# RWKV-7 style trunk layer: time mixing, pooling branch, gated per-layer embedding

A Trainium2 kernel in Tile, and a series of changes to it. Each change is traced through the code, then its result is given.

The kernel runs eight 128-channel blocks of a delta-rule recurrence over 512 tokens in eight chunks of 64, while the generators behind `pump` feed projection matmuls into the gaps. For each block `prepare_key`, `norm_key` and `scale_key` make the normalised key in `kk`, `prepare` and `scores` build the chunk operands, `invert` inverts triangular blocks held in `nb`, `gather` finishes the inverse, and `recur` walks the chunks. Block outputs are normalised by `scale`, then turned and gated by `finish` and `gate_out`, written to the DRAM tile `yd`, and later read by `load_y` for the output projection, which the final gate follows. Tiles of one tag share its slots, and tracked read and write dependencies give the semaphores between engines and DMAs. `issue_after` and `high_priority` only shape the order in which ready work issues.

## The inputs

The reference program's inputs, by name, type and shape:

~~~text
x: float32 [1, 512, 2048]
p: float32 [1, 1, 512, 256]
norm_g: float32 [1, 2048]
w_in: float32 [1, 2048, 6272]
mu: float32 [1, 3200]
w0: float32 [1, 1024]
w_up: float32 [1, 64, 1024]
a0: float32 [1, 1024]
a_up: float32 [1, 64, 1024]
v0: float32 [0, 1024]
v_down: float32 [0, 1024, 32]
v_up: float32 [0, 32, 1024]
k_k: float32 [1, 1024]
k_a: float32 [1, 1024]
r_k: float32 [1, 16, 64]
ln_w: float32 [1, 1024]
ln_b: float32 [1, 1024]
w_pool: float32 [1, 4, 256, 256]
pool_scale: float32 [1, 1024]
w_out: float32 [1, 2048, 2048]
w_ple: float32 [1, 256, 2048]
w_pg: float32 [1, 2048, 2048]
b_pg: float32 [1, 2048]
final_g: float32 [2048]
~~~

## The kernel

This version passes the check below. Parts that the changes do not touch are left out, as marked.

~~~python
import math
from contextlib import ExitStack
import concourse.bass as bass
import concourse.tile as tile
from concourse import mybir
from concourse.masks import make_identity
from concourse._compat import with_exitstack
F32 = mybir.dt.float32
F32R = mybir.dt.float32r
I32 = mybir.dt.int32
AF = mybir.ActivationFunctionType
ALU = mybir.AluOpType
P = 128
T = 512
D = 2048
KT = D // P
NT = T // P
DR = 1024
NJ = DR // P
LORA = 64
C = 64
NCH = T // C
DPLE = 256
WINDOWS = (2, 4, 8, 16)
O_R, O_K, O_V, O_L, O_G = 0, DR, 2 * DR, 3 * DR, 3 * DR + 128
O_U, O_GP = O_G + DR, O_G + 2 * DR
KAPPA = math.exp(-0.5)
CK = 4
@with_exitstack
def trunk_kernel(ctx: ExitStack, tc: tile.TileContext, x, p, norm_g, w_in, mu, w0, w_up, a0, a_up,
                 k_k, k_a, r_k, ln_w, ln_b, w_pool, pool_scale, w_out, w_ple, w_pg, b_pg, final_g, out):
    nc = tc.nc
    PSUM = bass.MemoryType.PSUM
    x, p, w_in, w_out, w_ple, w_pg = x[0], p[0, 0], w_in[0], w_out[0], w_ple[0], w_pg[0]
    out = out[0]
    cst = ctx.enter_context(tc.tile_pool(name="cst", bufs=1))
    dram = ctx.enter_context(tc.tile_pool(name="dram", bufs=2, space=bass.MemoryType.DRAM))
    wp = ctx.enter_context(tc.tile_pool(name="wp", bufs=4))
    hp = ctx.enter_context(tc.tile_pool(name="hp", bufs=1))
    s2 = ctx.enter_context(ExitStack())
    psA = s2.enter_context(tc.tile_pool(name="psA", bufs=2, space=PSUM))
    psM = s2.enter_context(tc.tile_pool(name="psM", bufs=3, space=PSUM))
    sx = ctx.enter_context(ExitStack())
    xp = sx.enter_context(tc.tile_pool(name="xp", bufs=4))
    psX = sx.enter_context(tc.tile_pool(name="psX", bufs=3, space=PSUM))
    xs = []
    def load_x(tt, parts):
        xt = xp.tile([P, D], F32, name=f"xt{tt}", tag="xt")
        w_ = D // parts
        for i in range(parts):
            nc.sync.dma_start(out=xt[:, i * w_:(i + 1) * w_], in_=x[tt * P:(tt + 1) * P, i * w_:(i + 1) * w_])
        xs.append(xt)
    load_x(0, 4)
    ngr = xp.tile([KT, P], F32, name="ngr", bufs=1)
    nc.sync.dma_start(out=ngr, in_=norm_g[0].rearrange("(r c) -> r c", c=P))
    load_x(1, 4)
    epsr = cst.tile([P, 1], F32, name="epsr")
    nc.gpsimd.memset(epsr, 1e-6)
    warm = cst.tile([P, 1], F32, name="warm")
    nc.scalar.activation(warm, epsr, AF.Sqrt)
    ident = cst.tile([P, P], F32, name="ident")
    make_identity(nc, ident)
    def keep_if(ap, pattern, cmp, base, mult, fill=0.0):
        nc.gpsimd.affine_select(out=ap, in_=ap, pattern=pattern, compare_op=cmp, fill=fill,
                                base=base, channel_multiplier=mult)
    blkf = xp.tile([P, P], F32, name="blkf", bufs=1)
# ... lines 67 to 69 left out
    blk = cst.tile([P, P], F32R, name="blk")
    nc.vector.tensor_copy(blk, blkf)
    seg = cst.tile([P, T], F32, name="seg")
    nc.gpsimd.memset(seg, 1.0)
    nc.gpsimd.memset(seg.rearrange("p (c t) -> p c t", t=C)[:, :, 0:1], 0.0)
    msk = cst.tile([P, 3, C], F32, name="msk")
# ... lines 76 to 80 left out
    i32 = cst.tile([P, 8, 32], F32, name="i32")
# ... lines 82 to 92 left out
    prow = xp.tile([nr, P], F32, name="prow", bufs=1)
    prm = cst.tile([P, nr], F32, name="prm")
    ngc = cst.tile([P, KT], F32, name="ngc")
    dprm = cst.tile([P, 25 + 9 * 8], F32, name="dprm")
    def pc(n_, i):
        return prm[:, col[n_] + i:col[n_] + i + 1]
    def dp(o, i):
        return dprm[:, o + i:o + i + 1]
    hhi = hp.tile([P, KT, T], F32R, name="hhi", tag="ahi")
    hlo = hp.tile([P, KT, T], F32R, name="hlo", tag="alo")
    def wsplit(src, kt, n, nm):
        raw = wp.tile([P, kt, n], F32, name=f"raw_{nm}", tag="raw")
        nc.sync.dma_start(out=raw, in_=src)
        hi = wp.tile([P, kt, n], F32R, name=f"whi_{nm}", tag="whi")
        lo = wp.tile([P, kt, n], F32R, name=f"wlo_{nm}", tag="wlo")
        nc.scalar.copy(hi, raw)
        nc.vector.tensor_tensor(lo, raw, hi.bitcast(F32), ALU.subtract)
        return hi, lo
    def split(hi, lo, src):
        c_ = nc.scalar.copy(hi, src)
        nc.vector.tensor_tensor(lo, src, hi.bitcast(F32), ALU.subtract)
        return c_
    def rsqrt(y, v, t):
        nc.vector.tensor_scalar(y.bitcast(I32), v.bitcast(I32), -0.5, float(0x5F3759DF), ALU.mult, ALU.add)
        nc.vector.tensor_scalar(v, v, -0.5, None, ALU.mult)
        for _ in range(3):
            if v.shape[-1] * v.shape[1] == 1:
                nc.vector.scalar_tensor_tensor(t, y, v, y, ALU.mult, ALU.mult)
            else:
                nc.vector.tensor_tensor(t, y, v, ALU.mult)
                nc.vector.tensor_tensor(t, t, y, ALU.mult)
            nc.vector.scalar_tensor_tensor(y, t, 1.5, y, ALU.add, ALU.mult)
    pin = [False]
    def mm(*a, **k):
        i = nc.tensor.matmul(*a, **k)
        return tc.keep_in_program_order(i) if pin[0] else i
    def tr(*a):
        i = nc.tensor.transpose(*a)
        return tc.keep_in_program_order(i) if pin[0] else i
    def mm3(ps, wh, wl, xh, xl, first, last):
        mm(ps, wh, xh, start=first, stop=False)
        mm(ps, wh, xl, start=False, stop=False)
        return mm(ps, wl, xh, start=False, stop=last)
    plan, ready = [], {}
    def plan_cols(c0, nm):
        for c in range(KT // CK):
            plan.append((nm, c, w_in[c * CK * P:(c + 1) * CK * P, c0:c0 + P].rearrange("(k p) n -> p k n", p=P), CK, P))
    def chunk(nm, c, ahead=2):
        while (nm, c) not in ready or ahead > 0:
            if (nm, c) in ready:
                ahead -= 1
            if not plan:
                break
            n_, c_, src, kt, w_ = plan.pop(0)
            if (n_, c_) not in ready:
                ready[n_, c_] = wsplit(src, kt, w_, f"{n_}_{c_}")
        return ready.pop((nm, c))
    yd = dram.tile([KT, P, T], F32, name="yd", bufs=1)
    LORD = (2, "l", "l", "l", "l", 3)
# ... lines 152 to 154 left out
    EC = 512
# ... lines 156 to 164 left out
    pled = dram.tile([T, D], F32, name="pled", bufs=1)
# ... lines 166 to 185 left out
    def load_l():
        n_, c_, src, kt, w_ = plan.pop(0)
        raw = wp.tile([P, kt, w_], F32, name=f"raw_{n_}_{c_}", tag="raw")
        nc.sync.dma_start(out=raw, in_=src)
        lraw.append(raw)
# ... lines 191 to 198 left out
    WPOS, SPOS = (5, 7, 9, 11), (5, 10)
    def stats(tt, parts=2):
        w_ = D // parts
        ss = xp.tile([P, parts], F32, name=f"ss{tt}", tag="ss")
        for i in range(parts):
            cs = slice(i * w_, (i + 1) * w_)
            junk = xp.tile([P, w_], F32, name=f"junk{tt}_{i}", tag=f"junk{i % 2}", bufs=2)
# ... lines 206 to 210 left out
        rs = xp.tile([P, 1], F32, name=f"rs{tt}", tag="rs")
# ... lines 212 to 221 left out
    pt = psM.tile([P, T], F32, name="pt_prm", tag="m")
# ... lines 223 to 225 left out
    zl = psA.tile([P, T], F32, name="zl", tag="acc")
    def half(hf):
        return slice(256 * hf, 256 * hf + 256)
    def xt_half(hf, d):
        hc = half(hf)
        pt = (psM, psX)[d % 2].tile([P, T], F32, name=f"pt_h{hf}_{d}", tag="mx"[d % 2])
        for i in range(2):
            src = xs[2 * hf + i][:, d * P:(d + 1) * P]
            nc.tensor.transpose(pt[:, i * P:(i + 1) * P], src, ident)
        nc.scalar.activation(hhi[:, d, hc], pt[:, 0:256], AF.Copy, scale=ngc[:, d:d + 1])
        nc.vector.scalar_tensor_tensor(hlo[:, d, hc], pt[:, 0:256], ngc[:, d:d + 1], hhi[:, d, hc].bitcast(F32),
                                       ALU.mult, ALU.subtract)
    def z_half(hf, d):
        hc = half(hf)
        wh, wl = wl_[d // CK]
        mm3(zl[:, hc], wh[:, d % CK, :], wl[:, d % CK, :], hhi[:, d, hc], hlo[:, d, hc], d == 0, d == KT - 1)
    wl_ = []
    for d in range(KT):
        xt_half(0, d)
        if d in WPOS:
            c = len(wl_)
            wh = wp.tile([P, CK, P], F32R, name=f"whi_l_{c}", tag="whi")
            wl = wp.tile([P, CK, P], F32R, name=f"wlo_l_{c}", tag="wlo")
# ... lines 249 to 257 left out
    pt = psM.tile([P, T], F32, name="pt_prm", tag="m")
# ... lines 259 to 262 left out
    for g, win in enumerate(WINDOWS):
        t_ = cst.tile([P, win], F32, name=f"rc{g}")
# ... lines 265 to 267 left out
    def derived(o, n_, cnt, m_, a_):
        nc.vector.tensor_scalar(dprm[:, o:o + cnt], prm[:, col[n_]:col[n_] + cnt], m_, a_, ALU.mult, ALU.add)
# ... lines 270 to 280 left out
    pp = spp.enter_context(tc.tile_pool(name="pp", bufs=2))
    s2a = ctx.enter_context(ExitStack())
    rw = s2a.enter_context(tc.tile_pool(name="rw", bufs=1))
    psS = s2a.enter_context(tc.tile_pool(name="psS", bufs=1, space=PSUM))
    psY = s2a.enter_context(tc.tile_pool(name="psY", bufs=2, space=PSUM))
    pin[0] = True
    wab = {}
    def load_ab(j):
        jc = slice(j * P, (j + 1) * P)
        w2 = []
        for nm, src in (("u", w_up), ("a", a_up)):
            raw = rw.tile([P, P], F32, name=f"{nm}r{j}", tag=f"l{nm}r")
            for h in range(2):
                nc.scalar.dma_start(out=raw[64 * h:64 * h + 64, :], in_=src[0, :, jc])
            w2.append((raw, rw.tile([P, P], F32R, name=f"{nm}s{j}", tag=f"l{nm}s")))
        wab[j] = w2
    load_ab(0)
    sbd = [rw.tile([P, P], F32, name=f"sbd{i}") for i in range(2)]
    zsp = [rw.tile([P, P], F32, name=f"zs{i}") for i in range(2)]
    uaz = [rw.tile([P, P], F32R, name=f"uaz{i}") for i in range(2)]
# ... lines 301 to 304 left out
    def shifted(ps, dst, mi):
        nc.scalar.activation(dst, ps, AF.Copy, scale=dp(0, mi))
        nc.vector.scalar_tensor_tensor(dst[:, 1:T], ps[:, 0:T - 1], pc("mu", mi), dst[:, 1:T], ALU.mult, ALU.add)
    def silu2(ps, dst):
        nc.scalar.activation(dst, ps, AF.Tanh, scale=0.5)
        nc.vector.scalar_tensor_tensor(dst, dst, 1.0, ps, ALU.add, ALU.mult)
    la = rw.tile([P, T], F32, name="la", tag="t", bufs=4)
    shifted(zl, la, 24)
    nc.scalar.activation(la[0:64, :], la[0:64, :], AF.Tanh)
    lal = rw.tile([P, T], F32R, name="lal")
    hh = []
    for nm, rows in (("u", slice(0, 64)), ("a", slice(64, 128))):
        dup = rw.tile([P, T], F32, name=f"dup_{nm}", tag="t", bufs=4)
        for h in range(2):
            nc.scalar.dma_start(out=dup[64 * h:64 * h + 64, :], in_=la[rows, :])
        t_ = rw.tile([P, T], F32R, name=f"{nm}hh")
# ... lines 321 to 326 left out
    def zcols(ps, nm):
        for c in range(KT // CK):
            wh, wl = chunk(nm, c)
            for k in range(CK):
                kk = c * CK + k
                mm3(ps, wh[:, k, :], wl[:, k, :], hhi[:, kk, :], hlo[:, kk, :], kk == 0, kk == KT - 1)
                place[0] = 3 * (kk + 1)
                yield 3
    def pool_unit(n):
        g, i = n // 4, n % 2
        win = WINDOWS[g]
        ps = psA.tile([P, T], F32, name=f"zb{n}", tag="acc")
        yield from zcols(ps, f"b{n}")
        if n % 4 < 2:
            u_ = pp.tile([P, T], F32, name=f"u{n}", tag="u")
# ... lines 342 to 344 left out
            while w_ < win:
                n_ = pp.tile([P, T], F32, name=f"sw{n}_{w_}", tag="sw")
# ... lines 347 to 351 left out
            if i == 0:
                dhl[g] = (pp.tile([P, 2, T], F32R, name=f"dh{g}", tag="dh", bufs=1),
                          pp.tile([P, 2, T], F32R, name=f"dl{g}", tag="dl", bufs=1))
# ... lines 355 to 358 left out
        sgp = pp.tile([P, T], F32, name=f"sgp{n}", tag="sgp", bufs=1)
        silu2(ps, sgp)
        pq = psM.tile([P, T], F32, name=f"pp{n}", tag="m")
# ... lines 362 to 369 left out
    def embed_unit(ec):
        ws = [chunk(f"e{ec}_{k}", 0) for k in range(2)]
        for tt in range(NT):
            ts_ = slice(tt * P, (tt + 1) * P)
            pq = (psA, psM)[tt % 2].tile([P, EC], F32, name=f"pple{ec}_{tt}", tag=("acc", "m")[tt % 2])
# ... lines 375 to 382 left out
            t_ = pp.tile([P, EC], F32, name=f"ple{ec}_{tt}", tag=("u", "sw")[tt % 2])
# ... lines 384 to 386 left out
    def stream():
        for kind, nm, j in jobs:
# ... lines 389 to 394 left out
            if kind == "p":
                for k in range(2):
                    pt = psM.tile([P, T], F32, name=f"ppt{k}", tag="m")
                    for tt in range(NT):
                        tr(pt[:, tt * P:(tt + 1) * P], pn[0][:, tt, k * P:(k + 1) * P], ident)
                    a_ = rw.tile([P, T], F32R, name=f"phi{k}", tag=("sk", "sr")[k], bufs=2)
                    b_ = rw.tile([P, T], F32R, name=f"plo{k}", tag=("sv", "sg")[k], bufs=2)
                    split(a_, b_, pt)
                    phl.append((a_, b_))
                yield 3
                continue
            ps = psA.tile([P, T], F32, name=f"z{nm}{j}", tag="acc")
            yield from zcols(ps, f"{nm}{j}")
            t_ = rw.tile([P, T], F32, name=f"s{nm}{j}", tag=f"s{nm}", bufs=2)
# ... lines 409 to 415 left out
    def pump(n):
        debt[0] += n
        while debt[0] > 0:
            c = next(big, None)
            if c is None:
                debt[0] = 0
                return
            debt[0] -= c
    def pump_to(n):
        debt[0] += n
        unit, half = sum(HC), HC[2]
        off = (place[0] + debt[0]) % unit
        debt[0] += min((-off, half - off, unit - off), key=abs)
        pump(0)
    def need(nm, j):
        while (nm, j) not in zt:
            if next(big, None) is None:
                assert (nm, j) in zt
        return zt[nm, j]
    pws, kks, nrs, read = {}, {}, {}, []
    H1, H2, H3, H4, H5, HE = 6, 12, 20, 8, 13, 40
    def decay_and_rate(j):
        (ur, us), (ar_, as_) = wab.pop(j)
        for raw, st, z_, lo, hi in ((ur, us, uaz[0], slice(64, 128), slice(0, 64)),
                                    (ar_, as_, uaz[1], slice(0, 64), slice(64, 128))):
            nc.scalar.copy(st, raw)
            nc.scalar.copy(z_[hi, :], raw[hi, :])
            nc.vector.tensor_tensor(st[lo, :], raw[lo, :], st[lo, :].bitcast(F32), ALU.subtract)
        ps = psM.tile([P, T], F32, name=f"pu{j}", tag="m")
        mm(ps, us, uhh, start=True, stop=False)
        mm(ps, uaz[0], lal, start=False, stop=True)
        sig = rw.tile([P, T], F32, name=f"sig{j}", tag="t", bufs=4)
        nc.scalar.activation(sig, ps, AF.Tanh, scale=0.5, bias=dp(81, j))
        nc.vector.tensor_scalar(sig, sig, 0.5, 0.5, ALU.mult, ALU.add)
        nc.vector.tensor_tensor_scan(sig, seg, sig, 0.0, ALU.mult, ALU.add)
        pw = rw.tile([P, NCH, C + 1], F32, name=f"pw{j}", tag="pw", bufs=2)
        ipw = rw.tile([P, NCH, C], F32, name=f"ipw{j}", tag="ipw")
        nc.gpsimd.memset(pw[:, :, 0:1], 1.0)
        sig3 = sig.rearrange("p (c t) -> p c t", t=C)
        nc.scalar.activation(pw[:, :, 1:C + 1], sig3, AF.Exp, scale=-KAPPA)
        nc.scalar.activation(ipw, sig3, AF.Exp, scale=KAPPA)
        ps = psM.tile([P, T], F32, name=f"pa{j}", tag="m")
        mm(ps, as_, ahh, start=True, stop=False)
        mm(ps, uaz[1], lal, start=False, stop=True)
        tha = rw.tile([P, T], F32, name=f"tha{j}", tag="tha")
        nc.scalar.activation(tha, ps, AF.Tanh, scale=0.5, bias=dp(25, j))
        pws[j] = (pw, ipw, tha)
    st_ = {}
    def prepare_key(j):
        k_ = need("k", j)
        kk = rw.tile([P, T], F32, name=f"kk{j}", tag="kk")
        nc.scalar.activation(kk, k_, AF.Square, scale=pc("k_k", j))
        kqh = rw.tile([P, T], F32R, name=f"kqh{j}", tag="t", bufs=4)
        kql = rw.tile([P, T], F32R, name=f"kql{j}", tag="t", bufs=4)
        split(kqh, kql, kk)
        kks[j] = (kk, kqh, kql)
    def norm_key(j):
        kk, kqh, kql = kks[j]
        ps = psM.tile([P, T], F32, name=f"pss{j}", tag="m")
        mm(ps, blk, kqh, start=True, stop=False)
        mm(ps, blk, kql, start=False, stop=True)
        if j == 0:
            nc.vector.tensor_scalar(kk, ps, 1e-24, None, ALU.max)
            nc.vector.reciprocal(kk, kk)
            return
        nc.scalar.copy(kk, ps)
        nrd = dram.tile([2, T], F32, name=f"nrd{j}", tag="nrd")
        nc.sync.dma_start(out=nrd, in_=kk[0::64, :])
        nr = rw.tile([P, 8], F32, name=f"nr{j}", tag="nr")
        nc.sync.dma_start(out=nr, in_=nrd.rearrange("h (p e) -> (h p) e", e=8))
        nrs[j] = nr
    def spread_norm(j):
        nr, kk = nrs.pop(j), kks[j][0]
        nc.vector.tensor_scalar(nr, nr, 1e-24, None, ALU.max)
        nc.vector.reciprocal(nr, nr)
        ird = dram.tile([2, T], F32, name=f"ird{j}", tag="ird")
        nc.sync.dma_start(out=ird.rearrange("h (p e) -> (h p) e", e=8), in_=nr)
        for h in range(2):
            nc.sync.dma_start(out=kk[64 * h:64 * h + 64], in_=ird[h:h + 1].to_broadcast([64, T]))
    def scale_key(j):
        k_, kk = need("k", j), kks[j][0]
        nc.vector.scalar_tensor_tensor(kk, k_, pc("k_k", j), kk, ALU.mult, ALU.mult)
        kks[j] = kk
    def prepare(j):
        k_, r_, v_ = need("k", j), need("r", j), need("v", j)
        pw, ipw, tha = pws.pop(j)
        kk = kks.pop(j)
        if j + 1 < NJ:
            load_ab(j + 1)
        ar = rw.tile([P, NCH // 2, 4, C], F32, name=f"ar{j}", tag="ar", bufs=2)
        bk = rw.tile([P, NCH // 2, 4, C], F32, name=f"bk{j}", tag="bk")
        k4 = kk.rearrange("p (q c t) -> p q c t", c=2, t=C)
        pw4 = pw.rearrange("p (q c) t -> p q c t", c=2)
        i4 = ipw.rearrange("p (q c) t -> p q c t", c=2)
        kp = rw.tile([P, T], F32, name=f"kp{j}", tag="kp")
        nc.vector.tensor_scalar(kp, tha, dp(33, j), dp(41, j), ALU.mult, ALU.add)
        nc.vector.tensor_tensor(kp, kp, k_, ALU.mult)
        nc.vector.tensor_scalar(tha, tha, 0.5, 0.5, ALU.mult, ALU.add)
        nc.vector.tensor_tensor(ar[:, :, 0::3, :], r_.rearrange("p (q c t) -> p q c t", c=2, t=C),
                                pw4[:, :, :, 1:C + 1], ALU.mult)
        nc.vector.tensor_tensor(bk[:, :, 0::3, :], kp.rearrange("p (q c t) -> p q c t", c=2, t=C), i4, ALU.mult)
        nc.vector.scalar_tensor_tensor(ar[:, :, 1:3, :], k_.rearrange("p (q c t) -> p q c t", c=2, t=C), dp(89, j),
                                       pw4[:, :, :, 0:C], ALU.mult, ALU.mult)
        nc.vector.tensor_tensor(kk, kk, tha, ALU.mult)
        made = nc.vector.tensor_tensor(bk[:, :, 1:3, :], k4, i4, ALU.mult)
        with tc.issue_after(made.ins):
            nc.vector.scalar_tensor_tensor(kp, r_, dp(49, j), kp, ALU.mult, ALU.mult)
            if gates:
                gates.pop()()
        kph = rw.tile([P, T], F32R, name=f"kph{j}", tag="t", bufs=4)
        kpl = rw.tile([P, T], F32R, name=f"kpl{j}", tag="t", bufs=4)
        split(kph, kpl, kp)
        bkd = dram.tile([P, NCH * P], F32, name=f"bkd{j}", tag="bkd")
        nc.sync.dma_start(out=bkd, in_=bk.rearrange("p q s c -> p (q s c)"))
        st_[j] = dict(pw=pw, ar=ar, bk=bk, bkd=bkd, v_=v_, kp=(kph, kpl))
    bkn = rw.tile([P, NCH, P], F32, name="bkn")
    def turn_key(j, hf):
        cs = slice(4 * hf, 4 * hf + 4)
        nc.vector.transpose(bkn[:, cs, :].rearrange("p c (b k) -> p (c b) k", k=32),
                            st_[j]["bg"][:, cs, :, :].rearrange("p c b k -> p (c b) k"))
    def scores(j):
        ar, bk, v_ = (st_[j][n_] for n_ in ("ar", "bk", "v_"))
        kph, kpl = st_[j].pop("kp")
        mt = rw.tile([P, 2, 8, 2, C], F32, name=f"mt{j}", tag="mt", bufs=2)
        pm = [[psM.tile([P, T], F32, name=f"pm{j}_{par}0", tag="m"),
               psY.tile([P, T], F32, name=f"pm{j}_{par}1", tag="y")] for par in range(2)]
# ... lines 542 to 552 left out
        ps = psM.tile([P, T], F32, name=f"pbo{j}", tag="m")
        mm(ps, blk, kph, start=True, stop=False)
        mm(ps, blk, kpl, start=False, stop=True)
        bv = rw.tile([P, T], F32, name=f"bv{j}", tag="bv", bufs=2)
        nc.vector.tensor_tensor(bv, ps, v_, ALU.mult)
        nd = dram.tile([2, 2, 8, 32, 32], F32, name=f"nd{j}", tag="nd")
        for par in range(2):
            pb = 64 * (1 - par)
            for b in range(2):
                rows = slice(pb + 32 * b, pb + 32 * b + 32)
                nc.sync.dma_start(out=nd[par, b].rearrange("u r c -> r u c"),
                                  in_=mt[rows, par, :, 1 - par, 32 * b:32 * b + 32])
        nb = []
        for i in range(2):
            t_ = rw.tile([P, 16, 32], F32, name=f"n32{j}_{i}", tag=("kk", "kp")[i])
            n_ = nc.sync.dma_start(out=t_, in_=nd[:, :, :, 16 * i:16 * i + 16, :].rearrange(
                "a b u r c -> (a b u) r c").unsqueeze(0).to_broadcast([4, 32, 16, 32]))
            nb.append(t_)
        bg = rw.tile([P, NCH, 4, 32], F32, name=f"bg{j}", tag="bk")
        with tc.issue_after(n_.ins):
            for q in range(4):
                nc.sync.dma_start(out=bg[32 * q:32 * q + 32],
                                  in_=st_[j]["bkd"].rearrange("(b k) (c q i) -> q k c b i", b=4, q=4, i=32)[q])
        st_[j].update(mt=mt, nb=nb, bv=bv, bg=bg)
    def invert(j):
        nb = st_[j].pop("nb")
        xw = rw.tile([P, 8, 32], F32, name=f"xw{j}", tag="xw")
        tm = rw.tile([P, 8, 32], F32, name=f"tm{j}", tag="tm")
        for s in range(31):
            n_, w_ = s // 4 + 1, 31 - s
            xin = i32 if s == 0 else xw
            nc.vector.tensor_tensor(tm[:, 0:n_, 0:w_], xin[:, 0:n_, s:s + 1].to_broadcast([P, n_, w_]),
                                    nb[s // 16][:, s % 16:s % 16 + 1, s + 1:32].to_broadcast([P, n_, w_]), ALU.mult)
            if s == 0:
                nc.gpsimd.tensor_copy(xw, i32)
            nc.vector.tensor_tensor(xw[:, 0:n_, s + 1:32], xw[:, 0:n_, s + 1:32], tm[:, 0:n_, 0:w_], ALU.add)
            yield
        xd = dram.tile([2, 2, 8, 8, 4, 32], F32, name=f"xd{j}", tag="xd")
        for q in range(4):
            nc.sync.dma_start(out=xd[:, :, :, :, q, :].rearrange("a b u i c -> (a b u) i c"),
                              in_=xw[32 * q:32 * q + 32])
        x1 = rw.tile([P, 8, C], F32, name=f"x1{j}", tag="x1", bufs=2)
        nc.gpsimd.memset(x1, 0.0)
        for par in range(2):
            pb = 64 * (1 - par)
            for b in range(2):
                read.append(nc.sync.dma_start(out=x1[pb + 32 * b:pb + 32 * b + 32, :, 32 * b:32 * b + 32],
                                              in_=xd[par, b].rearrange("u i q c -> (i q) u c")))
        st_[j]["x1"] = x1
    def gather(j):
        d = st_[j]
        v_, mt = d.pop("v_"), d["mt"]
        if j + 1 < NJ:
            if j == 0:
                prepare_key(1)
            decay_and_rate(j + 1)
        uv = rw.tile([P, NCH, P], F32, name=f"uv{j}", tag="uv")
        ps = psY.tile([P, T], F32, name=f"pv{j}", tag="y")
        for tt in range(NT):
            tr(ps[:, tt * P:(tt + 1) * P], v_[:, tt * P:(tt + 1) * P], ident)
        pv = ps.rearrange("p (t c) -> p t c", c=P)
        nc.scalar.copy(uv[0:64, 0::2, :], pv[0:64])
        nc.scalar.copy(uv[64:128, 1::2, :], pv[64:128])
        if j == 0:
            turn_key(0, 0)
# ... lines 618 to 620 left out
        if j == 0:
            norm_key(1)
        if j + 1 < NJ:
            with tc.issue_after(read[-1].ins):
                spread_norm(j + 1)
        pump(H5)
        pump(HX)
        x1 = d["x1"]
        def units(fn):
            for u in range(8):
                for par in range(2):
                    fn(u, par, 64 * (1 - par))
        y1 = rw.tile([P, 8, 32], F32, name=f"y1{j}", tag="tm")
        yt = [nc.vector.transpose(y1[pb:pb + 32], x1[pb:pb + 32, :, 0:32]) for pb in (0, 64)]
        with tc.issue_after(yt[0].ins), tc.issue_after(yt[1].ins):
            if normed:
                normed.pop()()
            if j + 1 < NJ:
                scale_key(j + 1)
        ps3 = psM.tile([P, 8, 32], F32, name=f"pq2{j}", tag="m")
        units(lambda u, par, pb: mm(ps3[pb + 32:pb + 64, u, :],
                                                  mt[pb:pb + 32, par, u, 1 - par, 32:64],
                                                  y1[pb:pb + 32, u, :], start=True, stop=True,
                                                  tile_position=(pb, pb + 32)))
        q2t = rw.tile([P, 8, 32], F32, name=f"q2{j}", tag="xw")
        with tc.high_priority(offset=HP):
            for pb in (0, 64):
                nc.scalar.copy(q2t[pb + 32:pb + 64], ps3[pb + 32:pb + 64])
        psv = psM.tile([P, 8, C], F32, name=f"pmv{j}", tag="m")
        units(lambda u, par, pb: mm(psv[pb:pb + 64, u, :], mt[64 - pb:128 - pb, par, u, 1 - par, :],
                                    uv[64 - pb:128 - pb, 2 * (u // 2) + par, 64 * (u % 2):64 * (u % 2) + 64],
                                    start=True, stop=True))
        ps4 = psM.tile([P, 8, 32], F32, name=f"px2{j}", tag="m")
        units(lambda u, par, pb: mm(ps4[pb:pb + 32, u, :], q2t[pb + 32:pb + 64, u, :],
                                                  x1[pb + 32:pb + 64, u, 32:64], start=True, stop=True,
                                                  tile_position=(pb + 32, pb)))
        for pb in (0, 64):
            nc.scalar.copy(x1[pb:pb + 32, :, 32:64], ps4[pb:pb + 32])
        mv = rw.tile([P, 4, P], F32, name=f"mv{j}", tag="mv")
        nc.scalar.copy(zsp[0][64:128, :].rearrange("p (h t) -> p h t", h=2), psv[64:128, 0:2, :])
        nc.scalar.copy(mv.rearrange("p q (h t) -> p (q h) t", h=2), psv)
        d["mv"] = mv
        pump(H1)
        if pending:
            gates.append(pending.pop()())
        pump(H1)
    def recur(j, work, between):
        d = st_.pop(j)
        pw, ar, mt, bv, uv, mv, x1 = (d[n_] for n_ in ("pw", "ar", "mt", "bv", "uv", "mv", "x1"))
        hop = [0]
        HC1, HC2, HC3 = HC
        lead = [None]
        def step():
            hop[0] += 1
            if hop[0] > HS:
                with tc.issue_after(lead[0].ins):
                    for _ in range(HN):
                        next(work, None)
        ysb = rw.tile([P, NT, P], F32, name=f"ysb{j}", tag="t", bufs=4)
        pys = {}
        for ch in range(NCH):
            par, q = ch % 2, ch // 2
            pb = 64 * (1 - par)
            cur, nxt = sbd[ch % 2], sbd[(ch + 1) % 2]
            pcc = pw[:, ch, C:C + 1]
            sl = slice((ch % 4) * P, (ch % 4 + 1) * P)
            if ch % 4 == 0:
                pys[ch // 4] = psY.tile([P, T], F32, name=f"py{j}_{ch}", tag="y")
            py = pys[ch // 4]
            zs = zsp[par]
            if ch > 0:
                mm(py[:, sl], ar[:, q, 2 * par:2 * par + 2, :], cur, start=ch in (1, 4), stop=True,
                                 skip_group_check=True)
                with tc.high_priority(offset=HP):
                    lead[0] = nc.vector.tensor_tensor(zs[pb:pb + 64], py[pb:pb + 64, sl], mv[pb:pb + 64, q, :],
                                                      ALU.add)
                step()
                pump(HC1)
            if ch == NCH - 1 and j + 1 < NJ:
                with tc.issue_after(lead[0].ins):
                    turn_key(j + 1, 0)
                    turn_key(j + 1, 1)
            psu = psS.tile([P, T], F32, name=f"pu{j}_{ch}", tag="s")
            mm(psu[:, 0:P], x1[:, 2 * q:2 * q + 2, :], zs, start=True, stop=True)
            for h in range(2):
                hc = slice(64 * h, 64 * h + 64)
                with tc.high_priority(offset=HP):
                    nc.scalar.copy(uv[pb:pb + 64, ch, hc], psu[hc, hc])
            step()
            pump(HC2)
            if j + 2 < NJ and ch == 5:
                norm_key(j + 2)
            if ch < NCH - 1:
                pss = psS.tile([P, T], F32, name=f"ps{j}_{ch}", tag="s")
                mm(pss[:, 0:P], bkn[:, ch, :], uv[:, ch, :], start=True, stop=True)
                for h in range(2):
                    hc = slice(64 * h, 64 * h + 64)
                    with tc.high_priority(offset=HP):
                        if ch == 0:
                            lead[0] = nc.vector.tensor_scalar(nxt[hc, hc], pss[hc, hc], pcc[hc], None, ALU.mult)
                        else:
                            lead[0] = nc.vector.scalar_tensor_tensor(nxt[hc, hc], pss[hc, hc], pcc[hc], s0p[hc, :],
                                                                     ALU.mult, ALU.add)
                s0p = rw.tile([P, C], F32, name=f"s0p{j}_{ch}", tag="s0p", bufs=2)
                pcn = pw[:, ch + 1, C:C + 1]
                if ch < NCH - 2:
                    for h in range(2):
                        hc = slice(64 * h, 64 * h + 64)
                        nc.gpsimd.tensor_scalar(s0p[hc, :], nxt[hc, hc], pcn[hc], None, ALU.mult)
            if ch == NCH - 1:
                for c0 in range(0, NCH, 4):
                    py = pys[c0 // 4]
# ... lines 733 to 741 left out
                    for pr in range(2):
                        yr = slice(64 * pr, 64 * pr + 64)
                        nc.scalar.copy(ysb[yr, c0 // 2:c0 // 2 + 2, :], py4[yr, pr::2, :])
            step()
            if j + 2 < NJ and ch == 4:
                prepare_key(j + 2)
            if ch == 0:
                between()
            else:
# ... lines 751 to 753 left out
        st = rw.tile([P, 8, 6], F32, name=f"st{j}", tag="st")
        mvr = rw.tile([P, 8, 2], F32, name=f"mvr{j}", tag="mvr")
        y8 = ysb.rearrange("p q (h c) -> p (q h) c", h=2)
        for i in range(8):
            nc.vector.bn_stats(st[:, i, :], y8[:, i, :])
        for i in range(8):
            nc.vector.bn_aggr(mvr[:, i, :], st[:, i, :])
        rs8 = rw.tile([P, 8, 1], F32, name=f"rs8{j}", tag="rs8")
        ve8 = rw.tile([P, 8, 1], F32, name=f"ve8{j}", tag="ve8")
        nc.vector.tensor_scalar(ve8, mvr[:, :, 1:2], 64e-5, None, ALU.add)
        nt8 = rw.tile([P, 8, 1], F32, name=f"nt8{j}", tag="nt8")
        rsqrt(rs8, ve8, nt8)
        def scale():
            for i in range(8):
                last = nc.vector.tensor_scalar(y8[:, i, :], y8[:, i, :], mvr[:, i, 0:1], rs8[:, i, :],
                                               ALU.subtract, ALU.mult)
            return last
        if j + 1 < NJ:
            normed.append(scale)
        else:
            scale()
        def finish():
            sg = need("g", j)
            ps = psM.tile([P, T], F32, name=f"pyt{j}", tag="m")
            for tt in range(NT):
                tr(ps[:, tt * P:(tt + 1) * P], ysb[:, tt, :], ident)
            yo = rw.tile([P, T], F32, name=f"yo{j}", tag="t", bufs=4)
            nc.scalar.activation(yo, ps, AF.Identity, scale=dp(57, j), bias=dp(65, j))
            def gate_out():
                nc.vector.tensor_tensor(yo, yo, bv, ALU.add)
                nc.vector.tensor_tensor(yo, yo, sg, ALU.mult)
                nc.scalar.dma_start(out=yd[j], in_=yo)
            return gate_out
        pending.append(finish)
    HC, HT, HX = (6, 9, 9), 130, 13
    HS, HN = 5, 2
    HP = 1000
    pending, normed, gates = [], [], []
    need("k", 0)
    need("r", 0)
    prepare_key(0)
    decay_and_rate(0)
    norm_key(0)
    scale_key(0)
    prepare(0)
    pump(H3)
# ... lines 800 to 805 left out
    for j in range(NJ):
        def between():
            pump(H3 if j + 1 < NJ else HC[2])
            if j + 1 < NJ:
                scores(j + 1)
                pump_to(H2)
        if j + 1 == NJ:
            pn.append(rw.tile([P, NT, DPLE], F32, name="pn", tag="ar", bufs=2))
            for h in range(2):
                nc.scalar.dma_start(out=pn[0][:, 2 * h:2 * h + 2, :],
                                    in_=p[256 * h:256 * h + 256, :].rearrange("(t p) q -> p t q", p=P))
        if j + 1 < NJ:
            prepare(j + 1)
        elif gates:
            gates.pop()()
        recur(j, invert(j + 1) if j + 1 < NJ else iter(()), between)
        if j + 1 < NJ:
            gather(j + 1)
    pump(HE)
    pending.pop()()()
    s2a.close()
    psB = ctx.enter_context(tc.tile_pool(name="psB", bufs=3, space=PSUM))
    lp = ctx.enter_context(tc.tile_pool(name="lp", bufs=1))
    sy = ctx.enter_context(ExitStack())
    ymp = sy.enter_context(tc.tile_pool(name="ymp", bufs=1))
    yhi = ymp.tile([P, KT, T], F32R, name="yhi")
    ylo = ymp.tile([P, KT, T], F32R, name="ylo")
    AHEAD = 6
    def load_y(k):
        t_ = ymp.tile([P, T], F32, name=f"yin{k}", tag="yin", bufs=AHEAD)
        nc.scalar.dma_start(out=t_, in_=yd[k])
        split(yhi[:, k, :], ylo[:, k, :], t_)
# ... lines 838 to 841 left out
    x2hi = hp.tile([P, KT, T], F32R, name="x2hi", tag="ahi")
    x2lo = hp.tile([P, KT, T], F32R, name="x2lo", tag="alo")
    x2d = dram.tile([T, D], F32, name="x2d", bufs=1)
    KEEP, LATE = 8, 4
    TP = 40
    nacc = [0]
    def acc_tile(nm):
        nacc[0] += 1
        pool, tag = (psB, "accb") if nacc[0] % 5 in (1, 2, 3) else (psA, "acc")
        return pool.tile([P, EC], F32, name=nm, tag=tag)
    def proj(w, hi_, lo_, ec, nm, ks=range(KT), tts=range(NT), keep=None, aside=None):
        acc = {tt: acc_tile(f"acc_{nm}{ec}_{tt}") for tt in tts}
        for i, k in enumerate(ks):
            src = w[k * P:(k + 1) * P, ec * EC:(ec + 1) * EC].unsqueeze(1)
            if nm == "o" and ec == 0 and i + AHEAD < KT:
                load_y(ks[i + AHEAD])
            if (f"{nm}{ec}_{k}", 0) in ready:
                wh, wl = ready.pop((f"{nm}{ec}_{k}", 0))
            elif nm == "o" and ec == 0 and i < 4:
                wh, wl = chunk(f"{nm}{ec}_{k}", 0)
            elif keep is None or LATE <= i < KT - KEEP:
                wh, wl = wsplit(src, 1, EC, f"{nm}{ec}_{k}")
            else:
                raw = wp.tile([P, 1, EC], F32, name=f"raw_{nm}{ec}_{k}", tag="raw")
                nc.sync.dma_start(out=raw, in_=src)
                if i < 2:
                    if i == 0:
                        two = [pp.tile([P, 2, EC], F32R, name=f"{g}k", tag=g, bufs=1) for g in ("dh", "dl")]
                    wh, wl = (g[:, i:i + 1, :] for g in two)
                else:
                    own = i < KT - 4
                    wh, wl = ((kp_ if own else wp).tile([P, 1, EC], F32R, name=f"{g}k{k}",
# ... lines 874 to 889 left out
    def recall(ec, pool):
        ples[ec] = []
        for tt in range(NT):
            t_ = pool.tile([P, EC], F32, name=f"pler{ec}_{tt}", tag="ple", bufs=4)
            nc.scalar.dma_start(out=t_, in_=pled[tt * P:(tt + 1) * P, ec * EC:(ec + 1) * EC])
            ples[ec].append(t_)
    for ec in range(D // EC):
# ... lines 897 to 899 left out
        for tt in range(NT):
            rows = slice(tt * P, (tt + 1) * P)
            t_ = pp.tile([P, EC], F32, name=f"x2_{ec}_{tt}", tag=("u", "sw")[tt // 2])
# ... lines 903 to 906 left out
        def turn(ec=ec, x2=x2):
            for i in range(EC // P):
                pt = psM.tile([P, T], F32, name=f"px2_{ec}_{i}", tag="m")
                for tt in range(NT):
                    nc.tensor.transpose(pt[:, tt * P:(tt + 1) * P], x2[tt][:, i * P:(i + 1) * P], ident)
                hi = split(x2hi[:, 4 * ec + i, :], x2lo[:, 4 * ec + i, :], pt)
            return hi
# ... lines 914 to 916 left out
    with tc.tile_pool(name="fp", bufs=2) as fp, tc.tile_pool(name="kp_", bufs=1) as kp_:
        x3 = [fp.tile([P, D], F32, name=f"x3_{tt}", bufs=1) for tt in range(NT)]
        ssq = [fp.tile([P, D // EC + 1], F32, name=f"ssq{tt}", bufs=1) for tt in range(NT)]
        LAST = D // EC - 1
        WIDE, ENDS = 256, 6
        kept = {}
        def vectors(ec):
            es = slice(ec * EC, (ec + 1) * EC)
            bB = fp.tile([P, EC], F32, name=f"bB{ec}", tag="bB")
            nc.scalar.dma_start(out=bB, in_=b_pg[0:1, es].to_broadcast([P, EC]))
            gB = fp.tile([P, EC], F32, name=f"gB{ec}", tag="gB")
            nc.scalar.dma_start(out=gB, in_=final_g[es].unsqueeze(0).to_broadcast([P, EC]))
            return bB, gB
        sq = [None]
        def behind(i, of):
            tc.add_manual_dep(i.ins, of.ins.name, mybir.DependencyInfo(mybir.DependencyClass.NoSync,
                                                                       mybir.DependencyReason.DATA))
        def gate(acc, ec, tt, cs, part, begun=None):
# ... lines 935 to 941 left out
            else:
                all_ = (lp if ec == LAST else fp).tile([P, EC], F32, name=f"gt{ec}_{tt}", **(
# ... lines 944 to 962 left out
        def mean(tt, parts):
            rs = fp.tile([P, 1], F32, name=f"frs{tt}", tag="frs")
            nc.vector.tensor_reduce(rs, ssq[tt][:, 0:parts], mybir.AxisListType.X, ALU.add)
            nc.vector.tensor_scalar(rs, rs, 1.0 / D, 1e-6, ALU.mult, ALU.add)
            return rs
        def root(tt, rs):
            if tt < NT - 1:
                sq[0] = nc.scalar.activation(rs, rs, AF.Sqrt)
            else:
                nc.scalar.activation(rs, ssq[tt][:, LAST + 1:LAST + 2], AF.Sqrt, bias=rs, scale=1.0 / D)
            if tt < NT - 1:
                with tc.issue_after(sq[0].ins):
                    nc.scalar.activation(warm, epsr, AF.Tanh)
            nc.vector.reciprocal(rs, rs)
            return rs
# ... lines 978 to 993 left out
        def fetch(ec, tt):
            x2_ = fp.tile([P, EC], F32, name=f"x2r{ec}_{tt}", tag="x2r", bufs=4)
            nc.scalar.dma_start(out=x2_, in_=x2d[tt * P:(tt + 1) * P, ec * EC:(ec + 1) * EC])
            pre[tt] = (x2_, ple[tt])
# ... lines 998 to 1015 left out
        for tt in range(NT):
            ts_ = slice(tt * P, (tt + 1) * P)
            def products(a_, ks, hc, first=False, last=True):
                for k in ks:
                    wh, wl = kept[k]
                    mm3(a_, x2hi[:, k, ts_], x2lo[:, k, ts_], wh[:, 0, hc], wl[:, 0, hc], first and k == ks[0],
                        last and k == ks[-1])
# ... lines 1023 to 1046 left out
_INS = ["x", "p", "norm_g", "w_in", "mu", "w0", "w_up", "a0", "a_up", "k_k", "k_a", "r_k", "ln_w", "ln_b",
        "w_pool", "pool_scale", "w_out", "w_ple", "w_pg", "b_pg", "final_g"]
def kernel(**inputs):
# ... lines 1050 to 1054 left out
    for name in _INS:
        a = _np.ascontiguousarray(inputs[name])
        arrays[f"in_{name}_dram"] = a
        args.append(nc.dram_tensor(f"in_{name}_dram", a.shape, mybir.dt.from_np(a.dtype), kind="ExternalInput").ap())
    args.append(nc.dram_tensor("out_dram", (1, T, D), F32, kind="ExternalOutput").ap())
# ... lines 1060 to 1064 left out
~~~

## The check

Each version is built for the chip and then run in the instruction-level simulator with its race detector on. The run must end, and the outputs must be finite and agree with the reference within bounds. A version can fail by a data race (a PSUM bank conflict among them), a semaphore race, a deadlock, NaN or inf, wrong values, a read of memory that it has not written, or a refusal by the build. The simulator fills memory that was never written with NaN and refuses most reads of bytes that still belong to an earlier tile. Tile gives a tile its slot at its first write; tiles of one tag take their slots in the order in which the code first writes them, while other ready work may be reordered; a deadlock over slots is found when the kernel is built.

## Change 1, to the kernel above

~~~diff
--- before.py
+++ after.py
@@ -763,15 +763,9 @@
         nc.vector.tensor_scalar(ve8, mvr[:, :, 1:2], 64e-5, None, ALU.add)
         nt8 = rw.tile([P, 8, 1], F32, name=f"nt8{j}", tag="nt8")
         rsqrt(rs8, ve8, nt8)
-        def scale():
-            for i in range(8):
-                last = nc.vector.tensor_scalar(y8[:, i, :], y8[:, i, :], mvr[:, i, 0:1], rs8[:, i, :],
-                                               ALU.subtract, ALU.mult)
-            return last
-        if j + 1 < NJ:
-            normed.append(scale)
-        else:
-            scale()
+        for i in range(8):
+            nc.vector.tensor_scalar(y8[:, i, :], y8[:, i, :], mvr[:, i, 0:1], rs8[:, i, :],
+                                    ALU.subtract, ALU.mult)
         def finish():
             sg = need("g", j)
             ps = psM.tile([P, T], F32, name=f"pyt{j}", tag="m")
~~~

The change drops the deferred `scale` closure and its entry in `normed`, and traces the eight `y8` scalings directly in `recur`, right after `rsqrt`, for every `j`. Two things are to be checked: whether `finish` transposes `ysb` only after all eight scalings by `mvr` and `rs8`, and whether `gather`, where `normed` is now always empty, needs nothing further from that list.

`finish` is appended to `pending` and called later: in `gather` through `gates.append(pending.pop()())`, or after the loop through `pending.pop()()()`. Both calls are traced after `recur` has traced the loop `for i in range(8)`. Its eight `tensor_scalar` calls write `y8`, a view of `ysb` with 4 x 2 = 8 slices of 64 columns, and read `mvr` and `rs8`, which `bn_aggr` and `rsqrt` wrote just before. Each `tr(ps[:, tt * P:(tt + 1) * P], ysb[:, tt, :], ident)` reads two of those slices, so a read-after-write dependency holds it behind their scalings. The same reads keep the slot of `ysb` owned until then.

`normed` is still created by `pending, normed, gates = [], [], []`, and the printed `normed.append(scale)` is gone. In `gather`, `if normed:` is false, and the value of `normed.pop()()` was never used there. `scale_key(j + 1)` stands under its own `if j + 1 < NJ:`, inside a block that needs only `yt[0]` and `yt[1]`, and it works on `kk`, not on `ysb`. Nothing in `gather` is left without its input.

Verdict: it passes the check.

Result: the version passed the check.

## Change 2, to the kernel above

~~~diff
--- before.py
+++ after.py
@@ -618,11 +618,8 @@
             turn_key(0, 1)
         pump(H4)
         d.update(uv=uv)
-        if j == 0:
-            norm_key(1)
         if j + 1 < NJ:
-            with tc.issue_after(read[-1].ins):
-                spread_norm(j + 1)
+            norm_key(j + 1)
         pump(H5)
         pump(HX)
         x1 = d["x1"]
~~~

In `gather`, the change replaces `norm_key(1)` at `j == 0` and the `spread_norm(j + 1)` call with `norm_key(j + 1)` whenever `j + 1 < NJ`. Two things are to be checked: whether `kqh` and `kql` still own their slots of tag `t` at each `norm_key` call, and whether `kk` holds the reciprocal of the clamped sum when `scale_key(j + 1)` multiplies by it.

Tag `t` has four slots. `gather(0)` needs three of them, for `kqh`, `kql` and `sig`. `recur(0)` still calls `prepare_key(2)` at `ch == 4` and `norm_key(2)` at `ch == 5`, and `gather(1)` reads the same pair again. In between, `ysb0` and `sig2` are written, and `kph1` and `kpl1` gave up their slots after `scores(1)`. Pair, `ysb0` and `sig2` make four, so `ysb0` and `sig2` find slots while the pair keeps its own.

For `j` = 1, `norm_key` passes over its `if j == 0:` branch, and `nc.scalar.copy(kk, ps)` leaves the plain sum of squares n in `kk`. For j above 0 the clamp, the reciprocal and the broadcast stand only in `spread_norm`, which no printed line calls now. `scale_key(1)` therefore multiplies by n instead of 1/n, a factor of n² too much.

`prepare(1)` carries this into `bk`, and `scores(1)` through `mt` into `nb`. In `invert(1)`, step s multiplies column s of `xw` by row s of `nb`, so `tm` collects up to s + 1 such entries over 31 steps. With n = 100 and normalised entries of 0.1, each is 1000, and thirteen make 1e39, past fp32's 3.4e38; a larger n needs fewer. `tm` turns non-finite inside `recur(0)`.

Verdict: it produces NaN or inf.

Result: the version produced NaN or inf.

~~~text
NonfiniteError: tm1_1870 has 734 nonfinite elements, 19.773706896551722%
~~~

## Change 3, to the kernel above

~~~diff
--- before.py
+++ after.py
@@ -432,7 +432,7 @@
             if next(big, None) is None:
                 assert (nm, j) in zt
         return zt[nm, j]
-    pws, kks, nrs, read = {}, {}, {}, []
+    pws, kks, late = {}, {}, [None]
     H1, H2, H3, H4, H5, HE = 6, 12, 20, 8, 13, 40
     def decay_and_rate(j):
         (ur, us), (ar_, as_) = wab.pop(j)
@@ -474,26 +474,10 @@
         ps = psM.tile([P, T], F32, name=f"pss{j}", tag="m")
         mm(ps, blk, kqh, start=True, stop=False)
         mm(ps, blk, kql, start=False, stop=True)
-        if j == 0:
-            nc.vector.tensor_scalar(kk, ps, 1e-24, None, ALU.max)
-            nc.vector.reciprocal(kk, kk)
-            return
-        nc.scalar.copy(kk, ps)
-        nrd = dram.tile([2, T], F32, name=f"nrd{j}", tag="nrd")
-        nc.sync.dma_start(out=nrd, in_=kk[0::64, :])
-        nr = rw.tile([P, 8], F32, name=f"nr{j}", tag="nr")
-        nc.sync.dma_start(out=nr, in_=nrd.rearrange("h (p e) -> (h p) e", e=8))
-        nrs[j] = nr
-    def spread_norm(j):
-        nr, kk = nrs.pop(j), kks[j][0]
-        nc.vector.tensor_scalar(nr, nr, 1e-24, None, ALU.max)
-        nc.vector.reciprocal(nr, nr)
-        ird = dram.tile([2, T], F32, name=f"ird{j}", tag="ird")
-        nc.sync.dma_start(out=ird.rearrange("h (p e) -> (h p) e", e=8), in_=nr)
-        for h in range(2):
-            nc.sync.dma_start(out=kk[64 * h:64 * h + 64], in_=ird[h:h + 1].to_broadcast([64, T]))
+        late[0] = nc.vector.tensor_scalar(kk, ps, 1e-24, None, ALU.max)
     def scale_key(j):
         k_, kk = need("k", j), kks[j][0]
+        nc.vector.reciprocal(kk, kk)
         nc.vector.scalar_tensor_tensor(kk, k_, pc("k_k", j), kk, ALU.mult, ALU.mult)
         kks[j] = kk
     def prepare(j):
@@ -596,15 +580,14 @@
         for par in range(2):
             pb = 64 * (1 - par)
             for b in range(2):
-                read.append(nc.sync.dma_start(out=x1[pb + 32 * b:pb + 32 * b + 32, :, 32 * b:32 * b + 32],
-                                              in_=xd[par, b].rearrange("u i q c -> (i q) u c")))
+                nc.sync.dma_start(out=x1[pb + 32 * b:pb + 32 * b + 32, :, 32 * b:32 * b + 32],
+                                  in_=xd[par, b].rearrange("u i q c -> (i q) u c"))
         st_[j]["x1"] = x1
     def gather(j):
         d = st_[j]
         v_, mt = d.pop("v_"), d["mt"]
         if j + 1 < NJ:
-            if j == 0:
-                prepare_key(1)
+            prepare_key(j + 1)
             decay_and_rate(j + 1)
         uv = rw.tile([P, NCH, P], F32, name=f"uv{j}", tag="uv")
         ps = psY.tile([P, T], F32, name=f"pv{j}", tag="y")
@@ -618,11 +601,8 @@
             turn_key(0, 1)
         pump(H4)
         d.update(uv=uv)
-        if j == 0:
-            norm_key(1)
         if j + 1 < NJ:
-            with tc.issue_after(read[-1].ins):
-                spread_norm(j + 1)
+            norm_key(j + 1)
         pump(H5)
         pump(HX)
         x1 = d["x1"]
@@ -631,11 +611,12 @@
                 for par in range(2):
                     fn(u, par, 64 * (1 - par))
         y1 = rw.tile([P, 8, 32], F32, name=f"y1{j}", tag="tm")
-        yt = [nc.vector.transpose(y1[pb:pb + 32], x1[pb:pb + 32, :, 0:32]) for pb in (0, 64)]
+        with tc.issue_after(late[0].ins):
+            yt = [nc.vector.transpose(y1[pb:pb + 32], x1[pb:pb + 32, :, 0:32]) for pb in (0, 64)]
         with tc.issue_after(yt[0].ins), tc.issue_after(yt[1].ins):
-            if normed:
-                normed.pop()()
-            if j + 1 < NJ:
+            end = normed.pop()() if normed else yt[1]
+        if j + 1 < NJ:
+            with tc.issue_after(yt[0].ins), tc.issue_after(end.ins):
                 scale_key(j + 1)
         ps3 = psM.tile([P, 8, 32], F32, name=f"pq2{j}", tag="m")
         units(lambda u, par, pb: mm(ps3[pb + 32:pb + 64, u, :],
@@ -708,8 +689,6 @@
                     nc.scalar.copy(uv[pb:pb + 64, ch, hc], psu[hc, hc])
             step()
             pump(HC2)
-            if j + 2 < NJ and ch == 5:
-                norm_key(j + 2)
             if ch < NCH - 1:
                 pss = psS.tile([P, T], F32, name=f"ps{j}_{ch}", tag="s")
                 mm(pss[:, 0:P], bkn[:, ch, :], uv[:, ch, :], start=True, stop=True)
@@ -743,8 +722,6 @@
                         yr = slice(64 * pr, 64 * pr + 64)
                         nc.scalar.copy(ysb[yr, c0 // 2:c0 // 2 + 2, :], py4[yr, pr::2, :])
             step()
-            if j + 2 < NJ and ch == 4:
-                prepare_key(j + 2)
             if ch == 0:
                 between()
             else:
@@ -816,8 +793,6 @@
                                     in_=p[256 * h:256 * h + 256, :].rearrange("(t p) q -> p t q", p=P))
         if j + 1 < NJ:
             prepare(j + 1)
-        elif gates:
-            gates.pop()()
         recur(j, invert(j + 1) if j + 1 < NJ else iter(()), between)
         if j + 1 < NJ:
             gather(j + 1)
~~~

The change computes the key norm's reciprocal in place in `kk` without the DRAM round trip, moves `prepare_key` and `norm_key` into `gather`, and removes the last pass's `gates.pop()()`. Two things are to be checked: whether the `y1` transposes placed after `late[0]` can issue in every `gather`, and whether every `gate_out` put in `gates` is called so that each `yd[j]` is written.

`norm_key(0)` sets `late[0]` before the loop, and each `gather` with `j + 1 < NJ` calls `norm_key(j + 1)`, which sets it again ahead of `y1`. `gather(7)` finds the instruction left by `gather(6)`. That `tensor_scalar` reads `ps`, made by two matmuls on `kqh` and `kql`, which come from `k_`; none of them reads `y1`. It is a Vector instruction traced earlier than the transposes, so the edge points backward and they can issue.

`recur(j)` appends `finish` for block j to `pending`. `gather(j + 1)` calls it, and `gates` receives that block's `gate_out`. The one printed call left is `gates.pop()()` in `prepare`. `prepare(2)` takes block 0's closure, and so on to `prepare(7)`, which takes block 5's.

`gather(7)` then adds block 6's closure. In the pass `j` = 7, `j + 1 < NJ` is false, so `prepare` is not called, and the `elif` branch is gone. After the loop, `pending.pop()()()` runs block 7's `finish` and its own `gate_out` only. `nc.scalar.dma_start(out=yd[j], in_=yo)` is never traced for j = 6, so all 128 x 512 elements of `yd[6]` stay unwritten NaN, and `load_y(6)` reads them.

Verdict: it produces NaN or inf.

Result: the version produced NaN or inf.

~~~text
NonfiniteError: yd_136 has 65536 nan elements, 100%
~~~

## Change 4, to the kernel above

~~~diff
--- before.py
+++ after.py
@@ -432,7 +432,7 @@
             if next(big, None) is None:
                 assert (nm, j) in zt
         return zt[nm, j]
-    pws, kks, nrs, read = {}, {}, {}, []
+    pws, kks, nrs = {}, {}, {}
     H1, H2, H3, H4, H5, HE = 6, 12, 20, 8, 13, 40
     def decay_and_rate(j):
         (ur, us), (ar_, as_) = wab.pop(j)
@@ -474,26 +474,21 @@
         ps = psM.tile([P, T], F32, name=f"pss{j}", tag="m")
         mm(ps, blk, kqh, start=True, stop=False)
         mm(ps, blk, kql, start=False, stop=True)
-        if j == 0:
-            nc.vector.tensor_scalar(kk, ps, 1e-24, None, ALU.max)
-            nc.vector.reciprocal(kk, kk)
-            return
         nc.scalar.copy(kk, ps)
         nrd = dram.tile([2, T], F32, name=f"nrd{j}", tag="nrd")
         nc.sync.dma_start(out=nrd, in_=kk[0::64, :])
         nr = rw.tile([P, 8], F32, name=f"nr{j}", tag="nr")
         nc.sync.dma_start(out=nr, in_=nrd.rearrange("h (p e) -> (h p) e", e=8))
         nrs[j] = nr
-    def spread_norm(j):
-        nr, kk = nrs.pop(j), kks[j][0]
+    def scale_key(j):
+        k_, kk = need("k", j), kks[j][0]
+        nr = nrs.pop(j)
         nc.vector.tensor_scalar(nr, nr, 1e-24, None, ALU.max)
         nc.vector.reciprocal(nr, nr)
         ird = dram.tile([2, T], F32, name=f"ird{j}", tag="ird")
         nc.sync.dma_start(out=ird.rearrange("h (p e) -> (h p) e", e=8), in_=nr)
         for h in range(2):
             nc.sync.dma_start(out=kk[64 * h:64 * h + 64], in_=ird[h:h + 1].to_broadcast([64, T]))
-    def scale_key(j):
-        k_, kk = need("k", j), kks[j][0]
         nc.vector.scalar_tensor_tensor(kk, k_, pc("k_k", j), kk, ALU.mult, ALU.mult)
         kks[j] = kk
     def prepare(j):
@@ -596,15 +591,14 @@
         for par in range(2):
             pb = 64 * (1 - par)
             for b in range(2):
-                read.append(nc.sync.dma_start(out=x1[pb + 32 * b:pb + 32 * b + 32, :, 32 * b:32 * b + 32],
-                                              in_=xd[par, b].rearrange("u i q c -> (i q) u c")))
+                nc.sync.dma_start(out=x1[pb + 32 * b:pb + 32 * b + 32, :, 32 * b:32 * b + 32],
+                                  in_=xd[par, b].rearrange("u i q c -> (i q) u c"))
         st_[j]["x1"] = x1
     def gather(j):
         d = st_[j]
         v_, mt = d.pop("v_"), d["mt"]
         if j + 1 < NJ:
-            if j == 0:
-                prepare_key(1)
+            prepare_key(j + 1)
             decay_and_rate(j + 1)
         uv = rw.tile([P, NCH, P], F32, name=f"uv{j}", tag="uv")
         ps = psY.tile([P, T], F32, name=f"pv{j}", tag="y")
@@ -618,11 +612,8 @@
             turn_key(0, 1)
         pump(H4)
         d.update(uv=uv)
-        if j == 0:
-            norm_key(1)
         if j + 1 < NJ:
-            with tc.issue_after(read[-1].ins):
-                spread_norm(j + 1)
+            norm_key(j + 1)
         pump(H5)
         pump(HX)
         x1 = d["x1"]
@@ -633,9 +624,9 @@
         y1 = rw.tile([P, 8, 32], F32, name=f"y1{j}", tag="tm")
         yt = [nc.vector.transpose(y1[pb:pb + 32], x1[pb:pb + 32, :, 0:32]) for pb in (0, 64)]
         with tc.issue_after(yt[0].ins), tc.issue_after(yt[1].ins):
-            if normed:
-                normed.pop()()
-            if j + 1 < NJ:
+            end = normed.pop()() if normed else yt[1]
+        if j + 1 < NJ:
+            with tc.issue_after(yt[0].ins), tc.issue_after(end.ins):
                 scale_key(j + 1)
         ps3 = psM.tile([P, 8, 32], F32, name=f"pq2{j}", tag="m")
         units(lambda u, par, pb: mm(ps3[pb + 32:pb + 64, u, :],
@@ -708,8 +699,6 @@
                     nc.scalar.copy(uv[pb:pb + 64, ch, hc], psu[hc, hc])
             step()
             pump(HC2)
-            if j + 2 < NJ and ch == 5:
-                norm_key(j + 2)
             if ch < NCH - 1:
                 pss = psS.tile([P, T], F32, name=f"ps{j}_{ch}", tag="s")
                 mm(pss[:, 0:P], bkn[:, ch, :], uv[:, ch, :], start=True, stop=True)
@@ -743,8 +732,6 @@
                         yr = slice(64 * pr, 64 * pr + 64)
                         nc.scalar.copy(ysb[yr, c0 // 2:c0 // 2 + 2, :], py4[yr, pr::2, :])
             step()
-            if j + 2 < NJ and ch == 4:
-                prepare_key(j + 2)
             if ch == 0:
                 between()
             else:
~~~

The change folds `spread_norm` into `scale_key`, sends `j == 0` through the same DRAM round trip, and traces `prepare_key(j + 1)` and `norm_key(j + 1)` in `gather`. Two things are to be checked: whether `prepare_key(j + 1)` obtains its `kk` and `t` slots in `gather` without a circular wait, and whether the multiply in `scale_key` reads `kk` only after both `ird` broadcasts land.

Tag `kk` has one slot. Before `prepare_key(j + 1)` its owner is `n32{j}_0`, read by `invert(j)` at steps 0 to 15. `gather` takes `d["x1"]`, which `invert` sets after its last step, so those reads are traced earlier and wait on nothing in `gather`. Tag `t` has four slots. `kph` and `kpl` of block j end in `scores(j)`, and the old `yo` ends in the `gate_out` called by `prepare(j)`. That leaves `ysb`, if present, plus `kqh`, `kql` and `sig`: four. The next `yo` follows the last reads of `kqh`, `kql` and `sig`, so no wait closes on itself.

`norm_key` fills `nrs[j]` for every j, 0 included, and `scale_key` pops it. `nr` holds 128 x 8 = 1024 values, two heads of 512. The two broadcasts write partitions 0 to 63 and 64 to 127 of `kk`, and the multiply reads all 128, so it depends on both. The Trainium skill's page "DMA: Bandwidth & Descriptors" says the full semaphore count means that the data has landed, and the generated waits use it. `issue_after` places the Vector work behind `end`, which needs no `nr`.

Verdict: it passes the check.

Result: the version passed the check.

## Change 5, on top of change 4

~~~diff
--- before.py
+++ after.py
@@ -489,6 +489,8 @@
         nc.sync.dma_start(out=ird.rearrange("h (p e) -> (h p) e", e=8), in_=nr)
         for h in range(2):
             nc.sync.dma_start(out=kk[64 * h:64 * h + 64], in_=ird[h:h + 1].to_broadcast([64, T]))
+    def scale_key(j):
+        k_, kk = need("k", j), kks[j][0]
         nc.vector.scalar_tensor_tensor(kk, k_, pc("k_k", j), kk, ALU.mult, ALU.mult)
         kks[j] = kk
     def prepare(j):
~~~

The change inserts a second `def scale_key(j)` line and its lookup of `k_` and `kk` between the `ird` broadcasts and the final multiply. Two things are to be checked: whether `prepare` still finds a bare tile in `kks[j]`, and whether the clamp, reciprocal and broadcast of `nr` into `kk` run for every `j` before `kk` is multiplied.

The inserted `def scale_key(j):` has the same indentation as the one above it, so it is a second function of that name in `trunk_kernel`. Its body is the lookup, the `scalar_tensor_tensor` and `kks[j] = kk`. The lookup takes element 0 of the tuple left by `prepare_key`, and the last line stores the bare tile, so `kk = kks.pop(j)` in `prepare` receives a tile.

Python binds the name to the later definition, and every call, `scale_key(0)` included, is made after both. The first body, with `nrs.pop(j)`, the clamp, the reciprocal and the `ird` broadcasts, is never called. In the version it starts from, `norm_key` writes `kk` only by `nc.scalar.copy(kk, ps)`, for j = 0 too. `kk` thus still holds the sum of squares n, and the multiply gives a key n² times too large.

`prepare(0)` puts it into `bk`, from which block 0's `mt` and `nb` follow. Step s of `invert(0)` brings one more row of `nb` into the products, up to s + 1 entries. With n = 100 and normalised entries of 0.1, each entry is 1000 and thirteen reach 1e39, above fp32's 3.4e38; a larger n needs fewer. Block 0's `tm` already becomes non-finite.

Verdict: it produces NaN or inf.

Result: the version produced NaN or inf.

~~~text
NonfiniteError: tm0_1084 has 763 nonfinite elements, 20.554956896551722%
~~~
